# A change to a kernel

A Trainium2 kernel in Tile. Each change is traced through the code before it is run; then its result is given, and at the end why.

## The inputs

From the reference program:

~~~python
D_MODEL = 1024
BATCH = 1
SEQ = 1024
DEPTH = 1
GLA_HEADS = 4
GLA_DK = D_MODEL // (2 * GLA_HEADS)
GLA_DV = D_MODEL // GLA_HEADS
GLA_RANK = 16
GLA_TAU = 16.0
GLA_CHUNK = 64
MLSTM_HEADS = 4
MLSTM_INNER = D_MODEL
MLSTM_DH = MLSTM_INNER // MLSTM_HEADS
MLSTM_CONV = 4
MLSTM_BLOCK = 4
MLSTM_NBLK = MLSTM_INNER // MLSTM_BLOCK
MLSTM_CHUNK = 64
FOX_HEADS = 8
FOX_DH = D_MODEL // FOX_HEADS
FOX_QBLOCK = 128
N_BRANCH = 3
D_FF = ((8 * D_MODEL // 3 + 255) // 256) * 256
FFN_CONV = 3
EPS = 1e-6
IN_SPLITS = (
    GLA_HEADS * GLA_DK, GLA_HEADS * GLA_DK, GLA_HEADS * GLA_DV, GLA_RANK, GLA_HEADS * GLA_DV,
    MLSTM_INNER, MLSTM_INNER,
    FOX_HEADS * FOX_DH, FOX_HEADS * FOX_DH, FOX_HEADS * FOX_DH, FOX_HEADS, FOX_HEADS * FOX_DH,
    N_BRANCH * D_MODEL,
)
N_IN = sum(IN_SPLITS)
kernel_name = 'hybrid_gla_mlstm_fox_convffn'
_first_inputs = setup_inputs
_narrow_inputs = setup_inputs
~~~

The reference program's inputs, by name, type and shape:

~~~text
x: float32 [1, 1024, 1024]
norm_mix: float32 [1, 1024]
w_in: float32 [1, 1024, 12312]
b_gate: float32 [1, 3, 1024]
gla_w_lr: float32 [1, 16, 512]
gla_b_lr: float32 [1, 512]
gla_norm: float32 [1, 1024]
mlstm_conv_w: float32 [1, 4, 1024]
mlstm_conv_b: float32 [1, 1024]
mlstm_wq: float32 [1, 256, 4, 4]
mlstm_wk: float32 [1, 256, 4, 4]
mlstm_wv: float32 [1, 256, 4, 4]
mlstm_w_i: float32 [1, 3072, 4]
mlstm_b_i: float32 [1, 4]
mlstm_w_f: float32 [1, 3072, 4]
mlstm_b_f: float32 [1, 4]
mlstm_skip: float32 [1, 1024]
mlstm_norm: float32 [1, 1024]
fox_b_f: float32 [1, 8]
w_branch: float32 [1, 3, 1024, 1024]
w_out: float32 [1, 1024, 1024]
norm_ffn: float32 [1, 1024]
ffn_w_up: float32 [1, 1024, 5632]
ffn_conv_w: float32 [1, 3, 5632]
ffn_conv_b: float32 [1, 5632]
ffn_w_down: float32 [1, 2816, 1024]
norm_final: float32 [1024]
~~~

## The kernel

This version passes the check below. Parts that the changes do not touch are left out, as marked.

~~~python
from contextlib import ExitStack
import concourse.bass as bass
import concourse.tile as tile
from concourse import mybir
F32 = mybir.dt.float32
F32R = mybir.dt.float32r
BF16 = mybir.dt.bfloat16
I32 = mybir.dt.int32
AF = mybir.ActivationFunctionType
ALU = mybir.AluOpType
PSUM = bass.MemoryType.PSUM
P = 128
T = 1024
D = 1024
KT = 8
NFF = 22
# ... lines 17 to 20 left out
for _name, _count in (
    ("nm", 8), ("nf", 8), ("bg", 24), ("blr", 4), ("gn", 8), ("cw", 32), ("cb", 8),
    ("sk", 8), ("mn", 8), ("fw", 132), ("fb", 44), ("gb", 1), ("fxb", 1),
):
    COLS[_name] = _n
# ... lines 26 to 35 stand in the diff
        self.written = set()
        self.const = ctx.enter_context(tc.tile_pool(name="const", bufs=1))
        self.dram = ctx.enter_context(tc.tile_pool(name="dram", bufs=1, space=bass.MemoryType.DRAM))
        self.psa = ctx.enter_context(tc.tile_pool(name="psa", bufs=4, space=PSUM))
        self.psg = ctx.enter_context(tc.tile_pool(name="psg", bufs=4, space=PSUM))
        self.big = ctx.enter_context(tc.tile_pool(name="big", bufs=1, reuse_waits="tile"))
        self.swp = ctx.enter_context(tc.tile_pool(name="swp", bufs=1, reuse_waits="tile"))
    def setup(self):
# ... lines 44 to 53 left out
        self.hb = c.tile([P, 24], F32, name="hb")
        nc.vector.tensor_scalar(self.hb, self.col("bg", 0, 24), 0.5, None, op0=ALU.mult)
# ... lines 56 to 61 left out
        else:
            self.y_d = self.dram.tile([3, KT, P, T], F32, name="y_d")
        self.g_d = self.dram.tile([24, P, T], F32, name="g_d")
# ... lines 65 to 69 left out
        self.x2_d = self.dram.tile([8, P, D], F32, name="x2_d")
# ... lines 71 to 76 left out
    def pg(self):
        return self.psg.tile([P, 512], F32, tag="s", name="pg")
    def slot(self, i, shape, dt, name):
        return self.big.tile(shape, dt, tag=f"b{i}", name=name)
    def pa(self):
        return self.psa.tile([P, 512], F32, tag="a", name="pa")
    def mm(self, out, lhsT, rhs, start, stop, skip=False):
        self.nc.tensor.matmul(out, lhsT=lhsT, rhs=rhs, start=start, stop=stop, skip_group_check=skip)
    def tr(self, out, in_):
        k = in_.shape[0]
        self.nc.tensor.transpose(out=out, in_=in_, identity=self.ident[:k, :k])
    def split(self, src, hi, lo, eng=None):
# ... lines 89 to 134 stand in the diff
                if 2 * h + m not in self.xms:
# ... lines 136 to 164 stand in the diff
        sm = pool.tile([P, 3], F32, tag="sm", name="sm", bufs=4)
        if vec:
            nc.vector.tensor_tensor_reduce(out=junk, in0=x, in1=x, scale=1.0, scalar=0.0, op0=ALU.mult,
                                           op1=ALU.add, accum_out=sm[:, 0:1])
        else:
            nc.scalar.activation(junk, x, AF.Square, accum_out=sm[:, 0:1])
        self.rsqrt(sm[:, 2:3], sm[:, 0:1], 1.0 / D, sm[:, 1:2], 1)
# ... lines 172 to 174 left out
    def turn4(self, xs, k):
        ps = self.pa()
        for i, x in enumerate(xs):
# ... lines 178 to 195 left out
    def put(self, xc, n, i, src, base, eng=None):
        t = self.slot(base[n] + i, [P, 2, 512], F32R, f"x{n}_{i}")
        self.split(src, t[:, 0, :], t[:, 1, :], eng)
        xc.setdefault(n, {})[i] = (t[:, 0, :], t[:, 1, :])
    def blocks1(self, xs, b, pool, gain, xc, base, qpool, qtag):
        nc = self.nc
        t1, b22 = [], []
        for i in range(4):
            ps = self.turn4(xs, i)
            t = pool.tile([P, 512], F32, tag="xs", name="t1", bufs=4)
            nc.vector.scalar_tensor_tensor(out=t, in0=ps, scalar=self.col(gain, i), in1=b[i],
                                           op0=ALU.mult, op1=ALU.subtract)
            t1.append(t)
            self.put(xc, 5, i, t, base)
        yield
        for i in range(4):
            ps = self.turn4(xs, 4 + i)
            q = qpool.tile([P, 512], F32, tag=qtag(i), name=f"b22_{i}")
            nc.scalar.activation(q, ps, AF.Copy, scale=self.col(gain, 4 + i))
            b22.append(q)
            nc.vector.tensor_tensor(out=t1[i], in0=q, in1=t1[i], op=ALU.subtract)
# ... lines 217 to 227 stand in the diff
            self.put(xc, 4, i, b[4 + i], base)
        yield
    def start(self, pool, xc, stream):
        xs = []
        def load(tt):
            x = pool.tile([P, D], F32, tag="x", name="x", bufs=4)
            self.nc.sync.dma_start(out=x, in_=self.a["x"][tt * P:(tt + 1) * P, :])
            return x
        xs = [load(tt) for tt in range(4)]
        self.setup()
        xs = [self.norm(x, pool, i % 2) for i, x in enumerate(xs)]
        b = self.blocks0(xs, pool, "nm")
        xs = [load(tt) for tt in range(4, 8)]
        for i in range(4):
            self.put(xc, 1, i, b[i], MAP_IN)
        next(stream)
# ... lines 244 to 252 stand in the diff
        wm = pool.tile([P, 8, 40], F32, name="wm")
        nc.sync.dma_start(out=wm, in_=self.a["w_misc"])
        wh = pool.tile([P, 8, 40], F32R, name="wmh")
        wl = pool.tile([P, 8, 40], F32R, name="wml")
        self.split(wm, wh, wl)
        glr = pool.tile([16, T], F32, name="glr")
        z = pool.tile([8, T], F32, name="fxz")
        e = pool.tile([8, T], F32, name="fxe")
        for hf in range(2):
            sl = slice(512 * hf, 512 * hf + 512)
            parts = [(n, 4 * kh) for n, kh in (((1, 0), (2, 1)), ((1, 0), (5, 0), (3, 1)))[hf]]
            ps = self.pa()
            for m, (n, k0) in enumerate(parts):
                for i in range(4):
                    xh, xl = xc[n][i]
                    k = k0 + i
                    first, last = m == 0 and i == 0, m == len(parts) - 1 and i == 3
# ... lines 270 to 287 left out
    def mx_post(self, mp, gx, pre):
# ... lines 289 to 307 left out
        for h in range(4):
            bd = mp.tile([P, 2, 2, P], F32, tag="th", name="bd")
# ... lines 310 to 315 left out
            for jj in range(2):
# ... lines 317 to 323 left out
                acc = mp.tile([P, T], F32, tag="acc", name="acc", bufs=2)
# ... lines 325 to 346 left out
                for hf in (1, 0):
                    sl = slice(hf * 512, hf * 512 + 512)
                    th = mp.tile([P, 512], F32, tag="th", name="th")
# ... lines 350 to 380 left out
        gp = mp.tile([40, 512], F32, name="gp")
# ... lines 382 to 407 left out
        ps = self.pa()
# ... lines 409 to 450 left out
        def split2(src, name, bufs, eng=None):
# ... lines 452 to 455 left out
        def load(g):
            h, c = divmod(g, 8)
            qks[g] = qk = pool.tile([P, 4, P], F32, tag="qk", name="qk", bufs=2)
            nc.sync.dma_start(out=qk, in_=self.qk_d[h, c])
            mw = pool.tile([P, 2, P], F32, tag="mw", name="mw", bufs=3)
            nc.sync.dma_start(out=mw, in_=mw_d[c, h].partition_broadcast(P))
            va = pool.tile([P, 258], F32, tag="va", name="va", bufs=3)
            nc.sync.dma_start(out=va, in_=self.mv_d[h, :, c, :])
            mb = mw[:, 0, :]
            nc.gpsimd.tensor_tensor(out=mb, in0=mb, in1=self.mposT, op=ALU.add)
            nc.scalar.activation(mb, mb, AF.Exp, scale=-1.0, bias=rcols[:, 0, c * 4 + h:c * 4 + h + 1])
            mbs[g] = mw
            vas[g] = va
# ... lines 469 to 485 left out
                kh = pool.tile([P, 256], F32R, tag="kh", name="kh", bufs=2)
# ... lines 487 to 568 left out
        side = []
# ... lines 570 to 588 left out
    def tick(self, side):
        for g in list(side):
            if next(g, self) is self:
                side.remove(g)
# ... lines 593 to 604 left out
        def split2(src, name, bufs, eng=None):
# ... lines 606 to 660 left out
        def prep(g):
            qi, ki, dec, _ = halves[g // 4]
            c = g % 4
            t0 = slice(c * P, c * P + 64)
            t1 = slice(c * P + 64, (c + 1) * P)
            kms[g] = km = pool.tile([P, P], F32, tag="km", name="km", bufs=2)
            nc.gpsimd.tensor_scalar(km[:, 0:64], ki[:, t0], dec[:, c, 0:1], None, op0=ALU.mult)
            nc.gpsimd.tensor_copy(out=km[:, 64:128], in_=ki[:, t1])
            if g % 8:
                qx = pool.tile([P, P], F32, tag="qx", name="qx", bufs=2)
                nc.gpsimd.tensor_copy(out=qx[:, 0:64], in_=qi[:, t0])
                nc.gpsimd.tensor_scalar(qx[:, 64:128], qi[:, t1], dec[:, c, 0:1], None, op0=ALU.mult)
                qxs[g] = split2(qx, "qx", 3)
            if g % 8 < 7:
                kss[g] = ks = pool.tile([P, P], F32, tag="ks", name="ks", bufs=2)
                nc.vector.tensor_scalar(ks, km, dec[:, c, 1:2], None, op0=ALU.mult)
# ... lines 677 to 740 left out
        side = [values(0)]
        for _ in prologue(0):
# ... lines 743 to 771 left out
    def fox(self, pool):
        nc = self.nc
        sc = float(128 ** -0.5)
# ... lines 775 to 779 left out
            kh = pool.tile([P, T], F32R, tag="kh", name="kh")
# ... lines 781 to 816 left out
        def probs(u, g):
# ... lines 818 to 831 left out
            for s0 in range(0, n, 512):
# ... lines 833 to 844 left out
                for dst, add in parts:
# ... lines 846 to 848 left out
                    last = sm[:, ns:ns + 1]
# ... lines 850 to 856 left out
        def turn(u, c):
            h, p = u
            hi = pool.tile([P, 2, 256], F32R, tag="pth", name="pth", bufs=2)
            lo = pool.tile([P, 2, 256], F32R, tag="ptl", name="ptl", bufs=2)
# ... lines 861 to 874 left out
        def mix(u, c):
            h, p = u
            vh, vl = vals[h]
            hi, lo = pts.pop((u, c))
# ... lines 879 to 894 left out
        side = []
# ... lines 896 to 906 left out
        for n, u in enumerate(units):
            h, p = u
            nxt = units[n + 1] if n + 1 < len(units) else None
            off = 2 if p == 3 else 0
            steps = max(p + 2, 3)
            for i in range(steps):
                if p == 3 and h < 7:
                    if i == 0:
                        load_k(h + 1)
                    if i == 3:
                        side.append(load_v(h + 1))
# ... lines 918 to 922 left out
                if nxt and off <= i < off + 2:
                    probs(nxt, i - off)
                    if i == off + 1 and n + 2 < len(units):
                        load_q(units[n + 2])
                self.tick(side)
                yield
# ... lines 929 to 935 stand in the diff
        bs = [load(0, i, 0) for i in range(n)]
        for i in range(n):
# ... lines 938 to 950 stand in the diff
            eng.tensor_tensor(out=ts[i], in0=b22, in1=ts[i], op=ALU.subtract)
# ... lines 952 to 957 stand in the diff
        yield
        for i in range(n):
            self.put(xc, 3, i, load(1, i, 1), base)
        yield
        for i in range(n):
            b = load(1, i, 0)
# ... lines 964 to 972 stand in the diff
            nc.sync.dma_start(out=th, in_=self.g_d[8 * b + j][:, sl])
            if y is not None:
                t = pool.tile([P, 512], F32, tag="mt", name="mt", bufs=2)
                nc.vector.tensor_tensor(out=t, in0=x, in1=y, op=ALU.add)
                x = t
            o = mg[j][:, sl]
# ... lines 979 to 985 stand in the diff
            mh[j] = self.slot(2 * j, [P, T], F32R, f"mh{j}")
            ml[j] = self.slot(2 * j + 1, [P, T], F32R, f"ml{j}")
            for hf in range(2):
                sl = slice(512 * hf, 512 * hf + 512)
# ... lines 990 to 1007 stand in the diff
    def prod(self, bank, w, x, start):
        wh, wl = w
        n = len(x)
        for k in range(n):
            ks = slice(k * P, (k + 1) * P)
            xh, xl = x[k]
# ... lines 1014 to 1077 stand in the diff
            dst = outs(m)[:, 512 * hf:512 * hf + 512]
            if y is None:
                nc.scalar.copy(out=dst, in_=x)
            else:
                nc.vector.tensor_tensor(out=dst, in0=x, in1=y, op=ALU.add)
        return post
    def to_dram(self, kinds):
        nc, st = self.nc, self.stp
        def post(m, hf, x, y):
            kind, dst, arg = kinds[m]
            sl = slice(512 * hf, 512 * hf + 512)
            t = st.tile([P, 512], F32, tag="st", name="st", bufs=4)
            src = x
            if y is not None:
                nc.vector.tensor_tensor(out=t, in0=x, in1=y, op=ALU.add)
                src = t
            if kind == "raw":
                if y is None:
                    nc.scalar.copy(out=t, in_=x)
            elif kind == "tanh":
                if arg is None:
                    nc.scalar.activation(t, src, AF.Tanh, scale=0.5)
                else:
                    nc.scalar.activation(t, src, AF.Tanh, scale=0.5, bias=arg)
            elif kind == "silu":
                th = st.tile([P, 512], F32, tag="sth", name="sth", bufs=1)
                nc.scalar.activation(th, src, AF.Tanh, scale=0.5)
                nc.vector.scalar_tensor_tensor(out=t, in0=th, scalar=1.0, in1=src, op0=ALU.add, op1=ALU.mult)
            nc.sync.dma_start(out=dst[:, sl], in_=t)
        return post
    def out_mm(self, ps, mh, ml, us, th, i, ks):
        ts_ = slice(th * 512 + i * P, th * 512 + (i + 1) * P)
        for k in ks:
            wh, wl = us[k // 2]
            ws = slice((k % 2) * 256, (k % 2) * 256 + 256)
# ... lines 1113 to 1116 left out
    def out_half(self, th, pool, mh, ml, xs):
        nc, a = self.nc, self.a
        sms = []
        for i in range(4):
# ... lines 1121 to 1124 left out
            sms.append(pool.tile([P, 8], F32, tag="sm", name="sm", bufs=8))
        for q in range(4):
            sl = slice(q * 256, q * 256 + 256)
            us = self.unit(a["w_out"][2 * q], "wo") + self.unit(a["w_out"][2 * q + 1], "wo")
            first = th == 0 and q == 0
            ps = [(self.pa if first else self.pg)()[:, 0:256] for _ in range(4)]
            for ks in ((range(6), range(6, 8)) if first else ()):
                for i in range(4):
                    self.out_mm(ps[i], mh, ml, us, th, i, ks)
            for i in range(4):
                if not first:
                    self.out_mm(ps[i], mh, ml, us, th, i, range(KT))
                x, sm = xs[i], sms[i]
                nc.vector.tensor_tensor(out=x[:, sl], in0=x[:, sl], in1=ps[i], op=ALU.add)
                junk = pool.tile([P, 256], F32, tag="xs", name="junk", bufs=4)
                nc.scalar.activation(junk, x[:, sl], AF.Square, accum_out=sm[:, q:q + 1])
                if q == 3:
                    nc.sync.dma_start(out=self.x2_d[4 * th + i], in_=x)
                    nc.vector.tensor_reduce(out=sm[:, 4:5], in_=sm[:, 0:4], axis=mybir.AxisListType.X, op=ALU.add)
# ... lines 1144 to 1192 stand in the diff
        sm = pool.tile([P, 3], F32, tag="fsm", name="fsm", bufs=3)
        nc.scalar.activation(junk, x, AF.Square, accum_out=sm[:, 0:1])
        self.rsqrt(sm[:, 2:3], sm[:, 0:1], 1.0 / D, sm[:, 1:2], 1)
        nc.vector.scalar_tensor_tensor(out=x, in0=x, scalar=sm[:, 2:3], in1=nfin, op0=ALU.mult, op1=ALU.mult)
# ... lines 1197 to 1218 stand in the diff
            rp = rows.enter_context(pool("mrow"))
            rcols = rp.tile([P, 3, 32], F32, name="rcols")
            decb = rp.tile([P, 32], F32, name="decb")
            mw_d = k.dram.tile([8, 4, 2, P], F32, name="mw_d")
            gx = rp.tile([P, 8, 8], F32, name="gx")
            mxs = top.enter_context(ExitStack())
            k.mp = mxs.enter_context(pool("mx"))
            def mixers():
                pre = k.pa()
                yield from k.mx_post(k.mp, gx, pre)
                mxs.close()
                with pool("mg") as mp:
                    yield from k.mgate(mp, gx, pre, rcols, decb, mw_d)
                    yield from k.misc(mp, xc)
                with pool("mh") as hp:
                    yield from k.mlstm(hp, rcols, decb, mw_d)
                rows.close()
                with pool("gla") as gp:
                    yield from k.gla(gp)
# ... lines 1238 to 1279 stand in the diff
                pass
            b = k.blocks0(xs, hp, "nf")
            for n in (1, 2):
                for i in range(4):
                    k.put(xc, n, i, b[i + 4 * (n - 1)], MAP_FF)
# ... lines 1285 to 1338 stand in the diff
    f = np.float32
    def kmajor(w, kt):
        return w.reshape(kt, P, w.shape[1]).transpose(1, 0, 2).reshape(P, kt * w.shape[1])
    win = g["w_in"][0]
    units = []
    def fm(c0):
        units.append(kmajor(win[:, c0:c0 + P], 8))
    def tok(w, c0, out):
        for i in range(2):
            out.append(kmajor(w[512 * i:512 * i + 512, c0:c0 + 256], 4))
    misc = np.zeros((D, 40), f)
# ... lines 1350 to 1377 left out
    def put(name, v, i=0):
        v = v.reshape(-1, P)
        cols[:, COLS[name] + i:COLS[name] + i + v.shape[0]] = v.T
# ... lines 1381 to 1399 left out
    up = np.tril(np.ones((P, P), bool), -1)
# ... lines 1401 to 1405 left out
    def bd(w):
# ... lines 1407 to 1436 left out
~~~

## The check

Each version is built for the chip and then run in the instruction-level simulator with its race detector on. The run must end, and the outputs must be finite and agree with the reference within bounds. A version can fail by a data race, a semaphore race, a deadlock, NaN or inf, wrong values, a read of memory that it has not written, or a refusal by the build. The simulator fills memory that was never written with NaN and refuses most reads of bytes that still belong to an earlier tile. Tile gives a tile its slot at its first write; tiles of one tag take their slots in the order in which the code first writes them, while other ready work may be reordered; a deadlock over slots is found when the kernel is built. The race detector takes semaphore waits and drains, with what follows from them, as order. Queue order serves between TensorE's matmuls and transposes, except in the row-tile case below; on another engine it does not order a compute instruction's write after an earlier compute instruction's read, whatever the distance. It also counts as data races, when nothing orders them, two engines on one PSUM bank and 32-partition quadrant, reads included; two matmuls from different row tiles of one tiling mode into one bank and quadrant; and two Pool instructions in which different Q7 cores both read or both write the same 16 partitions, the cores being counted from each operand's start partition. A wait on an engine's compute instruction covers its earlier compute instructions. Most reads of SBUF or PSUM bytes last written under another tensor's name are refused, padding included.

## Change 1, to the kernel above

~~~diff
--- before.py
+++ after.py
@@ -26,10 +26,46 @@
     _n += _count
 NCOLS = _n
 U_MX, U_MZ, U_GLA, U_FOX, U_GATE = 0, 8, 16, 40, 72
-MAP_IN = {1: 0, 5: 4, 2: 8, 6: 12, 7: 16, 3: 20, 4: 24}
-MAP_FF = {1: 16, 5: 20, 2: 24, 6: 0, 3: 4, 7: 8, 4: 12}
-MAP_DN = {1: 16, 5: 20, 2: 24, 6: 0, 7: 8, 3: 4, 4: 12}
+MAP_IN = {1: 0, 5: 4, 6: 8, 2: 12, 7: 16, 3: 20, 4: 24}
+MAP_FF = {1: 16, 2: 20, 5: 24, 6: 0, 7: 4, 3: 8, 4: 12}
 DN_CHUNKS = (6, 8, 8)
+class Job:
+    def __init__(self, src1, src2, xc, post, name, nk=4, done=None, wide=False, acc=None):
+        self.src, self.xc, self.post, self.name, self.nk = (src1, src2), xc, post, name, nk
+        self.done, self.wide, self.acc = done, wide, acc
+        self.raw, self.w, self.after = None, {}, {}
+def products(jobs, lead=0):
+    prev = None
+    head = []
+    for n, j in enumerate(jobs):
+        if n < lead:
+            head.append(j)
+            yield j, 1
+            yield j, 2
+            if n < lead - 1:
+                continue
+            for i, h in enumerate(head):
+                yield h, 5
+                if i:
+                    yield head[i - 1], 3
+                yield h, 6
+                if i:
+                    yield head[i - 1], 4
+                yield h, 7
+            prev = j
+            continue
+        yield j, 1
+        yield j, 5
+        if prev is not None:
+            yield prev, 3
+        yield j, 6
+        if prev is not None:
+            yield prev, 4
+        yield j, 2
+        yield j, 7
+        prev = j
+    yield prev, 3
+    yield prev, 4
 class Kern:
     def __init__(self, ctx, tc, a):
         self.ctx, self.tc, self.nc, self.a = ctx, tc, tc.nc, a
@@ -89,46 +125,35 @@
         self.nc.scalar.copy(out=hi, in_=src)
         (eng or self.nc.vector).tensor_tensor(out=lo, in0=src, in1=hi.bitcast(F32), op=ALU.subtract)
     def unit(self, src, name="w"):
-        raw = self.swp.tile([P, T], F32, tag="raw", name=f"{name}_raw", bufs=3)
+        raw = self.swp.tile([P, T], F32, tag="raw", name=f"{name}_raw", bufs=4)
         self.nc.sync.dma_start(out=raw, in_=src)
         out = []
         for i in range(2):
-            hi = self.swp.tile([P, 512], F32R, tag="sh", name=f"{name}h", bufs=5)
-            lo = self.swp.tile([P, 512], F32R, tag="sl", name=f"{name}l", bufs=5)
+            hi = self.swp.tile([P, 512], F32R, tag="sh", name=f"{name}h", bufs=4)
+            lo = self.swp.tile([P, 512], F32R, tag="sl", name=f"{name}l", bufs=4)
             self.split(raw[:, 512 * i:512 * i + 512], hi, lo)
             out.append((hi, lo))
         return out
-    def gemm(self, src, xh, xl, name="w"):
-        w = self.unit(src, name)
-        ps = [self.pg() for _ in range(2)]
-        for k in range(KT):
-            wh, wl = w[k // 4]
-            ks = slice((k % 4) * P, (k % 4) * P + P)
-            for n, (w_, x) in enumerate(((wh, xh[k]), (wh, xl[k]), (wl, xh[k]))):
-                for hf in range(2):
-                    self.mm(ps[hf], w_[:, ks], x[:, hf * 512:hf * 512 + 512],
-                            start=(k == 0 and n == 0), stop=(k == KT - 1 and n == 2))
-        return ps
     def rsqrt(self, out, ss, scale, tmp, n):
         nc = self.nc
         nc.vector.tensor_scalar(tmp, ss, scale, EPS, op0=ALU.mult, op1=ALU.add)
         nc.gpsimd.tensor_tensor(out=out, in0=tmp, in1=self.mhalf[:, :n], op=ALU.pow)
-    def pair(self, u, xc, kinds, name, keys, early=False):
+    def pair(self, u, xc, kinds, name, keys):
         w = self.a["w_in"]
-        yield from self.strassen(w[u], w[u + 1], xc, self.to_dram(kinds), name, None, early)
-        self.written.update(keys)
+        return Job(w[u], w[u + 1], xc, self.to_dram(kinds), name, done=lambda: self.written.update(keys))
     def stream(self, xc):
         def gla(h, part):
             u0 = U_GLA + 6 * h
             if part == 0:
-                yield from self.pair(u0, xc, [("raw", self.gq_d[h], None), ("raw", self.gk_d[h], None)], "gqk",
-                                     [("gq", h), ("gk", h)], h == 0)
+                yield self.pair(u0, xc, [("raw", self.gq_d[h], None), ("raw", self.gk_d[h], None)], "gqk",
+                                [("gq", h), ("gk", h)])
             else:
-                yield from self.pair(u0 + 2, xc, [("raw", self.gv_d[2 * h + i], None) for i in range(2)], "gv",
-                                     [("gv", 2 * h), ("gv", 2 * h + 1)])
-                yield from self.pair(u0 + 4, xc, [("silu", self.r_d[2 * h + i], None) for i in range(2)], "gr",
-                                     [("gr", 2 * h), ("gr", 2 * h + 1)])
+                yield self.pair(u0 + 2, xc, [("raw", self.gv_d[2 * h + i], None) for i in range(2)], "gv",
+                                [("gv", 2 * h), ("gv", 2 * h + 1)])
+                yield self.pair(u0 + 4, xc, [("silu", self.r_d[2 * h + i], None) for i in range(2)], "gr",
+                                [("gr", 2 * h), ("gr", 2 * h + 1)])
         yield from gla(0, 0)
+        yield from gla(1, 0)
         self.xms = {}
         for h in range(4):
             def dst(m, h=h):
@@ -136,29 +161,25 @@
                     self.xms[2 * h + m] = self.mp.tile([P, T], F32, tag="xm", name="xm", bufs=3)
                 return self.xms[2 * h + m]
             w = self.a["w_in"]
-            yield from self.strassen(w[U_MX + 2 * h], w[U_MX + 2 * h + 1], xc, self.to_tiles(dst), "mx")
-            self.written.update([("mx", 2 * h), ("mx", 2 * h + 1)])
+            yield Job(w[U_MX + 2 * h], w[U_MX + 2 * h + 1], xc, self.to_tiles(dst), "mx",
+                      done=lambda h=h: self.written.update([("mx", 2 * h), ("mx", 2 * h + 1)]))
         for h in range(4):
-            yield from self.pair(U_MZ + 2 * h, xc, [("silu", self.z_d[2 * h + i], None) for i in range(2)], "mz",
-                                 [("z", 2 * h), ("z", 2 * h + 1)])
+            yield self.pair(U_MZ + 2 * h, xc, [("silu", self.z_d[2 * h + i], None) for i in range(2)], "mz",
+                            [("z", 2 * h), ("z", 2 * h + 1)])
         for h in range(4):
-            if h:
+            if h > 1:
                 yield from gla(h, 0)
             yield from gla(h, 1)
         for h in range(8):
             u0 = U_FOX + 4 * h
-            yield from self.pair(u0, xc, [("raw", self.fq_d[h], None), ("raw", self.fk_d[h], None)], "fqk",
-                                 [("fq", h), ("fk", h)])
-            yield from self.pair(u0 + 2, xc, [("raw", self.fv_d[h], None), ("tanh", self.fo_d[h], None)], "fvo",
-                                 [("fv", h), ("fo", h)])
-        for m in range(0, 22, 2):
-            yield from self.pair(U_GATE + m, xc,
-                                 [("tanh", self.g_d[m + i], self.hb[:, m + i:m + i + 1]) for i in range(2)], "gate",
-                                 [("g", m), ("g", m + 1)])
-    def last_pair(self, xc):
-        m = 22
-        yield from self.pair(U_GATE + m, xc,
-                             [("tanh", self.g_d[m + i], self.hb[:, m + i:m + i + 1]) for i in range(2)], "gate", [])
+            yield self.pair(u0, xc, [("raw", self.fq_d[h], None), ("raw", self.fk_d[h], None)], "fqk",
+                            [("fq", h), ("fk", h)])
+            yield self.pair(u0 + 2, xc, [("raw", self.fv_d[h], None), ("tanh", self.fo_d[h], None)], "fvo",
+                            [("fv", h), ("fo", h)])
+        for m in range(0, 24, 2):
+            yield self.pair(U_GATE + m, xc,
+                            [("tanh", self.g_d[m + i], self.hb[:, m + i:m + i + 1]) for i in range(2)], "gate",
+                            [("g", m), ("g", m + 1)])
     def norm(self, x, pool, vec):
         nc = self.nc
         junk = pool.tile([P, D], BF16, tag="xs", name="junk", bufs=4)
@@ -217,11 +238,11 @@
             self.put(xc, 6, i, t1[i], base)
         yield
         for i in range(4):
-            self.put(xc, 3, i, b22[i], base)
-        yield
-        for i in range(4):
             nc.gpsimd.tensor_tensor(out=b[i], in0=t1[i], in1=b[i], op=ALU.subtract)
             self.put(xc, 7, i, b[i], base)
+        yield
+        for i in range(4):
+            self.put(xc, 3, i, b22[i], base)
         yield
         for i in range(4):
             nc.gpsimd.tensor_tensor(out=b[4 + i], in0=b[4 + i], in1=t1[i], op=ALU.subtract)
@@ -244,9 +265,10 @@
         xs = [self.norm(x, pool, i % 2) for i, x in enumerate(xs)]
         for i in range(4):
             self.put(xc, 2, i, b[4 + i], MAP_IN, self.nc.gpsimd if i < 2 else None)
+        for _ in range(3):
+            next(stream)
         for n, _ in enumerate(self.blocks1(xs, b, pool, "nm", xc, MAP_IN, pool, lambda i: f"q{i}")):
-            next(stream)
-            if n == 0:
+            for _ in range(1 if n < 2 else 2):
                 next(stream)
     def misc(self, pool, xc):
         nc = self.nc
@@ -929,7 +951,7 @@
     def combos(self, pool, n, block, xc, base, eng):
         nc = self.nc
         def load(kh, i, hf):
-            t = pool.tile([P, 512], F32, tag="yb", name="yb", bufs=5)
+            t = pool.tile([P, 512], F32, tag="yb", name="yb", bufs=4)
             nc.sync.dma_start(out=t, in_=block(kh, i, hf))
             return t
         ts = [None] * n
@@ -938,13 +960,10 @@
             self.put(xc, 1, i, bs[i], base)
         yield
         for i in range(n):
-            b12 = load(0, i, 1)
             ts[i] = pool.tile([P, 512], F32, tag=f"T{i}", name="T")
-            eng.tensor_tensor(out=ts[i], in0=b12, in1=bs[i], op=ALU.subtract)
+            nc.sync.dma_start(out=ts[i], in_=block(0, i, 1))
+            eng.tensor_tensor(out=ts[i], in0=ts[i], in1=bs[i], op=ALU.subtract)
             self.put(xc, 5, i, ts[i], base)
-        yield
-        for i in range(n):
-            self.put(xc, 2, i, load(1, i, 0), base)
         yield
         for i in range(n):
             b22 = load(1, i, 1)
@@ -952,6 +971,9 @@
             self.put(xc, 6, i, ts[i], base)
         yield
         for i in range(n):
+            self.put(xc, 2, i, load(1, i, 0), base)
+        yield
+        for i in range(n):
             b = load(0, i, 0)
             eng.tensor_tensor(out=b, in0=ts[i], in1=b, op=ALU.subtract)
             self.put(xc, 7, i, b, base)
@@ -964,9 +986,10 @@
             eng.tensor_tensor(out=b, in0=b, in1=ts[i], op=ALU.subtract)
             self.put(xc, 4, i, b, base)
         yield
-    def merge_pair(self, pool, n, b, p, mg, xc):
+    def merge_job(self, env, n, b, p, xc):
         nc, a = self.nc, self.a
         def post(m, hf, x, y):
+            pool, mg = env["pool"], env["mg"]
             j = 2 * p + m
             sl = slice(512 * hf, 512 * hf + 512)
             th = pool.tile([P, 512], F32, tag="gth", name="gth", bufs=2)
@@ -979,7 +1002,7 @@
             nc.vector.scalar_tensor_tensor(out=th if n else o, in0=th, scalar=1.0, in1=x, op0=ALU.add, op1=ALU.mult)
             if n:
                 nc.gpsimd.tensor_tensor(out=o, in0=o, in1=th, op=ALU.add)
-        return self.strassen(a["w_br"][8 * b + 2 * p], a["w_br"][8 * b + 2 * p + 1], xc, post, "br")
+        return Job(a["w_br"][8 * b + 2 * p], a["w_br"][8 * b + 2 * p + 1], xc, post, "br", wide=True)
     def merged_split(self, mg, js, mh, ml):
         nc = self.nc
         for j in js:
@@ -990,18 +1013,9 @@
                 nc.scalar.activation(mh[j][:, sl], mg[j][:, sl], AF.Copy, scale=0.5)
                 nc.vector.scalar_tensor_tensor(out=ml[j][:, sl], in0=mg[j][:, sl], scalar=0.5,
                                                in1=mh[j][:, sl].bitcast(F32), op0=ALU.mult, op1=ALU.subtract)
-    def strassen_lead(self, src, xc, post, s1, name="w"):
-        nc, wp = self.nc, self.swp
-        r = wp.tile([P, T], F32, tag="raw", name=f"{name}_raw", bufs=3)
-        nc.sync.dma_start(out=r, in_=src)
-        ba = self.pg()
-        self.prod(ba, self.wsplit(r[:, 0:512], "a11"), xc[1], True)
-        nc.scalar.copy(out=s1, in_=ba)
-        self.prod(ba, self.wsplit(r[:, 512:1024], "a12"), xc[2], False)
-        post(0, 0, ba, None)
     def wsplit(self, a, nm):
-        hi = self.swp.tile([P, 512], F32R, tag="sh", name=f"{nm}h", bufs=5)
-        lo = self.swp.tile([P, 512], F32R, tag="sl", name=f"{nm}l", bufs=5)
+        hi = self.swp.tile([P, 512], F32R, tag="sh", name=f"{nm}h", bufs=4)
+        lo = self.swp.tile([P, 512], F32R, tag="sl", name=f"{nm}l", bufs=4)
         n = a.shape[1]
         self.split(a, hi[:, 0:n], lo[:, 0:n])
         return hi, lo
@@ -1014,64 +1028,100 @@
             self.mm(bank, wh[:, ks], xh, start and k == 0, False, True)
             self.mm(bank, wh[:, ks], xl, False, False, True)
             self.mm(bank, wl[:, ks], xh, False, k == n - 1, True)
-    def strassen(self, src1, src2, xc, post, name="w", s1=None, early=False, nk=4):
-        nc, wp = self.nc, self.swp
-        H = P * nk
+    def load_w(self, job):
+        H = P * job.nk
         raw = []
-        for s in (src1, src2):
-            r = wp.tile([P, T], F32, tag="raw", name=f"{name}_raw", bufs=3)
-            nc.sync.dma_start(out=r[:, 0:2 * H] if len(s.shape) == 2 else
-                              r[:, 0:2 * H].rearrange("p (j t) -> p j t", t=P), in_=s)
+        for src in job.src:
+            r = self.swp.tile([P, T], F32, tag="raw", name=f"{job.name}_raw", bufs=4)
+            self.nc.sync.dma_start(out=r[:, 0:2 * H] if len(src.shape) == 2 else
+                                   r[:, 0:2 * H].rearrange("p (j t) -> p j t", t=P), in_=src)
             raw.append(r)
-        a11, a12, a21, a22 = (raw[i][:, H * k:H * k + H] for i in range(2) for k in range(2))
-        lead = s1 is not None
+        job.raw = [raw[i][:, H * k:H * k + H] for i in range(2) for k in range(2)]
+    def prep(self, job, p):
+        a11, a12, a21, a22 = job.raw
+        H = P * job.nk
         def comb(a, b, op, nm):
-            t = wp.tile([P, 512], F32, tag="ws", name=nm, bufs=3)[:, 0:H]
-            nc.gpsimd.tensor_tensor(out=t, in0=a, in1=b, op=op)
+            t = self.swp.tile([P, 512], F32, tag="ws", name=nm, bufs=3)[:, 0:H]
+            self.nc.gpsimd.tensor_tensor(out=t, in0=a, in1=b, op=op)
             return t
-        def keep(bank, nm):
-            t = wp.tile([P, 512], F32, tag="sc", name=nm, bufs=4)
-            nc.scalar.copy(out=t, in_=bank)
+        if p == 1:
+            src = a11
+        elif p == 2:
+            src = a12
+        elif p == 4:
+            src = a22
+        elif p == 5:
+            src = job.sum1 = comb(a21, a22, ALU.add, "sum1")
+        elif p == 6:
+            src = job.sum2 = comb(job.sum1, a11, ALU.subtract, "sum2")
+        elif p == 7:
+            src = comb(a11, a21, ALU.subtract, "sum3")
+        else:
+            src = comb(a12, job.sum2, ALU.subtract, "sum4")
+        job.w[p] = self.wsplit(src, f"w{p}")
+    def compute(self, job, p):
+        nc, post, acc = self.nc, job.post, job.acc
+        x = job.xc[p]
+        def bank():
+            return self.pa() if job.wide else self.pg()
+        def keep(b, nm):
+            t = self.swp.tile([P, 512], F32, tag="sc", name=nm, bufs=4)
+            nc.scalar.copy(out=t, in_=b)
             return t
-        if not lead:
-            ba = self.pg()
-            self.prod(ba, self.wsplit(a11, "a11"), xc[1], True)
-            s1 = keep(ba, "s1")
-            yield
-        bc = self.pg()
-        sum1 = comb(a21, a22, ALU.add, "sum1")
-        self.prod(bc, self.wsplit(sum1, "sum1"), xc[5], True)
-        s5 = keep(bc, "s5")
-        yield
-        if not lead:
-            self.prod(ba, self.wsplit(a12, "a12"), xc[2], False)
-            post(0, 0, ba, None)
-            yield
-        bb = self.pg()
-        sum2 = comb(sum1, a11, ALU.subtract, "sum2")
-        self.prod(bb, self.wsplit(sum2, "sum2"), xc[6], True)
-        nc.vector.tensor_tensor(out=s1, in0=s1, in1=bb, op=ALU.add)
-        yield
-        def p3():
-            sum4 = comb(a12, sum2, ALU.subtract, "sum4")
-            self.prod(bc, self.wsplit(sum4, "sum4"), xc[3], False)
-            post(0, 1, s1, bc)
-        if early:
-            p3()
-            yield
-        bd = self.pg()
-        sum3 = comb(a11, a21, ALU.subtract, "sum3")
-        self.prod(bd, self.wsplit(sum3, "sum3"), xc[7], True)
-        s7 = keep(bd, "s7")
-        nc.gpsimd.tensor_tensor(out=s7, in0=s5, in1=s7, op=ALU.add)
-        yield
-        if not early:
-            p3()
-            yield
-        self.prod(bd, self.wsplit(a22, "a22"), xc[4], False)
-        post(1, 1, s1, s7)
-        post(1, 0, s1, bd)
-        yield
+        if p == 1:
+            job.x = self.pg()
+        elif p == 5:
+            job.z = bank()
+        elif p == 2:
+            job.y = bank()
+        b = {1: "x", 6: "x", 7: "x", 4: "x", 5: "z", 3: "z", 2: "y"}[p]
+        b = getattr(job, b)
+        self.prod(b, job.w.pop(p), x, p in (1, 5, 2))
+        if acc is not None:
+            if p == 1 or p == 2:
+                acc(0, 0, b)
+            elif p == 6 or p == 3:
+                acc(0, 1, b)
+            elif p == 7:
+                acc(1, 1, job.z)
+                acc(1, 1, b)
+            elif p == 4:
+                acc(1, 0, b)
+        elif p == 1:
+            job.s1 = keep(b, "s1")
+        elif p == 5:
+            job.s5 = keep(b, "s5")
+        elif p == 6:
+            job.u2 = keep(b, "u2")
+        elif p == 2:
+            post(0, 0, job.s1, b)
+        elif p == 3:
+            post(0, 1, job.u2, b)
+        elif p == 7:
+            post(1, 1, job.s5, b)
+        elif p == 4:
+            post(1, 0, b, None)
+        if p == 4 and job.done is not None:
+            job.done()
+        for f in job.after.get(p, ()):
+            f()
+    def gemms(self, jobs, lead=0):
+        seq = products(jobs, lead)
+        due = []
+        while True:
+            while len(due) <= AHEAD:
+                nxt = next(seq, None)
+                if nxt is None:
+                    break
+                job, p = nxt
+                if job.raw is None:
+                    self.load_w(job)
+                self.prep(job, p)
+                due.append(nxt)
+            if not due:
+                return
+            self.compute(*due.pop(0))
+            yield
     def to_tiles(self, outs):
         nc = self.nc
         def post(m, hf, x, y):
@@ -1144,49 +1194,46 @@
                     self.rsqrt(sm[:, 6:7], sm[:, 4:5], 1.0 / D, sm[:, 5:6], 1)
                     nc.vector.tensor_scalar(x, x, sm[:, 6:7], None, op0=ALU.mult)
             yield
-    def ffn_up(self, pool, xc, leads):
+    def ffn_jobs(self, xc, tiles, bg):
         nc, a = self.nc, self.a
-        for j in range(NFF):
-            yield
-            ua = pool.tile([P, T], F32, tag="u", name="ua", bufs=4)
-            ug = pool.tile([P, T], F32, tag="u", name="ug", bufs=4)
-            s1 = None
-            if j < len(leads):
-                s1, c11 = leads[j]
-                nc.vector.tensor_copy(out=ua[:, 0:512], in_=c11)
-            for _ in self.strassen(a["w_up"][j], a["w_up"][NFF + j], xc, self.to_tiles(lambda m: (ua, ug)[m]), "up", s1,
-                                   j == 0):
-                if j == NFF - 1:
-                    yield
+        def act(j, pool, ua, ug):
             cs = []
             for u, m in ((ua, j), (ug, NFF + j)):
-                c = pool.tile([P, T], F32, tag="c", name="c", bufs=4)
+                c = pool().tile([P, T], F32, tag="c", name="c", bufs=3)
                 nc.scalar.activation(c, u, AF.Identity, scale=self.col("fw", 88 + m), bias=self.col("fb", m))
+                yield
                 for tap in range(2):
                     s = 2 - tap
                     nc.vector.scalar_tensor_tensor(out=c[:, s:], in0=u[:, :T - s], scalar=self.col("fw", 44 * tap + m),
                                                    in1=c[:, s:], op0=ALU.mult, op1=ALU.add)
+                    yield
                 cs.append(c)
             ca, cg = cs
-            th = pool.tile([P, T], F32, tag="fth", name="fth", bufs=1)
+            th = pool().tile([P, T], F32, tag="fth", name="fth", bufs=1)
             nc.scalar.activation(th, cg, AF.Tanh, scale=0.5)
+            yield
             nc.vector.scalar_tensor_tensor(out=cg, in0=th, scalar=1.0, in1=cg, op0=ALU.add, op1=ALU.mult)
+            yield
             nc.vector.scalar_tensor_tensor(out=ca, in0=cg, scalar=0.5, in1=ca, op0=ALU.mult, op1=ALU.mult)
             nc.sync.dma_start(out=self.f_d[j], in_=ca)
-    def down_pair(self, p, k0, nk, acc, xc):
+            yield
+        for j in range(NFF):
+            us = {}
+            def dst(m, j=j, us=us):
+                if m not in us:
+                    us[m] = tiles(j, m)
+                return us[m]
+            def done(j=j, us=us):
+                bg.append(act(j, lambda: tiles.pool, us[0], us[1]))
+            yield Job(a["w_up"][j], a["w_up"][NFF + j], xc, self.to_tiles(dst), "up", done=done, wide=True)
+    def down_job(self, p, k0, nk, acc, xc):
         nc = self.nc
-        def post(m, hf, x, y):
+        def add(m, hf, b):
             o = acc[2 * p + m][:, 512 * hf:512 * hf + 512]
-            if y is None:
-                nc.vector.tensor_tensor(out=o, in0=o, in1=x, op=ALU.add)
-            else:
-                last = k0 + nk == NFF
-                eng = nc.vector if last or y.tensor.name.startswith("pg") else nc.gpsimd
-                eng.tensor_tensor(out=o, in0=o, in1=y, op=ALU.add)
-                (nc.vector if last else nc.gpsimd).tensor_tensor(out=o, in0=o, in1=x, op=ALU.add)
+            nc.vector.tensor_tensor(out=o, in0=o, in1=b, op=ALU.add)
         src = [self.f_d[k0:k0 + nk, :, (2 * p + m) * P:(2 * p + m + 1) * P].rearrange("j p t -> p j t")
                for m in range(2)]
-        return self.strassen(src[0], src[1], xc, post, "dn", nk=nk // 2)
+        return Job(src[0], src[1], xc, None, "dn", nk=nk // 2, wide=True, acc=add)
     def finish(self, pool, x, tt, nfin):
         nc = self.nc
         junk = pool.tile([P, D], BF16, tag="junk", name="junk")
@@ -1197,22 +1244,53 @@
         nc.sync.dma_start(out=self.a["out"][tt * P:(tt + 1) * P, :], in_=x)
 LEADS = 2
 PRO = 1
-FIN = 3
-LAGD = 6
-LAG = 6
 RATE = 10
 MLX = 3
 NX = 110
+AHEAD = 2
+ORDER = (1, 5, 6, 2, 7, 3, 4)
 def body(tc, stop=None, **a):
     def pool(name, side=None, **kw):
         return tc.tile_pool(name=name, bufs=1, side=side, reuse_waits="tile", **kw)
+    def hook(job, gen):
+        for p in ORDER:
+            job.after.setdefault(p, []).append(lambda: next(gen))
     with ExitStack() as ctx:
         k = Kern(ctx, tc, a)
         stage = ctx.enter_context(ExitStack())
+        right = ctx.enter_context(ExitStack())
+        order = (1, 0, 2)
+        xc = {}
+        xcs = [{} for _ in order]
+        mrg = {}
+        def merge_combos(b, dst):
+            return k.combos(mrg["pool"], 4, lambda kh, i, hf: k.y_d[b, 4 * kh + i][:, 512 * hf:512 * hf + 512], dst,
+                            MAP_IN, k.nc.vector)
+        last_in = []
+        def all_jobs():
+            prev = None
+            for job in k.stream(xc):
+                prev = job
+                yield job
+            for n, b in enumerate(order):
+                prev_last = prev
+                jobs = [k.merge_job(mrg, n, b, p, xcs[n]) for p in range(4)]
+                last_in.append((prev_last, n, b))
+                for job in jobs:
+                    prev = job
+                    yield job
+        mh, ml = {}, {}
+        def watched():
+            jobs = list(all_jobs())
+            for last, n, b in last_in:
+                hook(last, Lazy(lambda b=b, n=n: merge_combos(b, xcs[n])))
+            for i, p in enumerate((1, 5, 2)):
+                jobs[-1].after.setdefault(p, []).append(
+                    lambda i=i: k.merged_split(mrg["mg"], (2 * i, 2 * i + 1), mh, ml))
+            yield from jobs
         with ExitStack() as top:
             k.stp = stage.enter_context(pool("stp", side="right"))
-            xc = {}
-            stream = k.stream(xc)
+            stream = k.gemms(watched(), LEADS)
             with pool("start") as sp:
                 k.start(sp, xc, stream)
             rows = top.enter_context(ExitStack())
@@ -1238,42 +1316,57 @@
                 with pool("fox") as fp:
                     yield from k.fox(fp)
             mix = mixers()
-            for n, _ in enumerate(stream):
+            for n in range(12, 12 + 7 * 45):
+                next(stream)
                 next(mix, None)
                 if n >= NX and n % RATE == RATE - 1 or n >= 300:
                     next(mix, None)
             for _ in mix:
                 pass
-        right = ctx.enter_context(ExitStack())
-        mh, ml = {}, {}
-        order = (1, 0, 2)
         with pool("mrg") as gp:
-            def merge_combos(b, dst):
-                return k.combos(gp, 4, lambda kh, i, hf: k.y_d[b, 4 * kh + i][:, 512 * hf:512 * hf + 512], dst, MAP_IN,
-                                k.nc.vector)
-            xcs = [{} for _ in order]
-            due = [(28 * n + i + LAG, n) for n in range(3) for i in range(7)]
-            gens = [merge_combos(b, xcs[n]) for n, b in enumerate(order)]
-            clock = [0]
-            def tick():
-                while due and due[0][0] <= clock[0]:
-                    next(gens[due.pop(0)[1]])
-                clock[0] += 1
-            for _ in k.last_pair(xc):
-                tick()
+            mrg["pool"] = gp
+            while ("g", 23) not in k.written:
+                next(stream)
             stage.close()
             gr = right.enter_context(pool("mg", side="right"))
-            mg = [gr.tile([P, T], F32, name=f"mg{j}") for j in range(8)]
-            for n, b in enumerate(order):
-                for p in range(4):
-                    for i, _ in enumerate(k.merge_pair(gp, n, b, p, mg, xcs[n])):
-                        tick()
-                        if n == 2 and p == 3 and i < 3:
-                            k.merged_split(mg, (2 * i, 2 * i + 1), mh, ml)
+            mrg["mg"] = mg = [gr.tile([P, T], F32, name=f"mg{j}") for j in range(8)]
+            for _ in stream:
+                pass
             k.merged_split(mg, (6, 7), mh, ml)
         right.close()
-        xc, leads = {}, []
+        xc = {}
         lp = right.enter_context(pool("lead", side="right"))
+        bg = []
+        class Tiles:
+            pool = None
+            def __call__(self, j, m):
+                if m == 0 and j < LEADS:
+                    return lp.tile([P, T], F32, name=f"ua{j}")
+                return self.pool.tile([P, T], F32, tag="u", name="u", bufs=4)
+        tiles = Tiles()
+        chunks, k0 = [], 0
+        for nk in DN_CHUNKS:
+            chunks.append((k0, nk))
+            k0 += nk
+        xcs = [{} for _ in chunks]
+        acc, dn = [], {}
+        def down_combos(c, dst):
+            k0, nk = chunks[c]
+            return k.combos(dn["pool"], nk // 2,
+                            lambda kh, i, hf: a["w_dn"][k0 + kh * (nk // 2) + i][:, 512 * hf:512 * hf + 512],
+                            dst, MAP_FF, k.nc.vector if c else k.nc.gpsimd)
+        def ffn():
+            jobs = list(k.ffn_jobs(xc, tiles, bg))
+            last = jobs[-1]
+            for c, (k0, nk) in enumerate(chunks):
+                hook(last, Lazy(lambda c=c: down_combos(c, xcs[c])))
+                for p in range(4):
+                    jobs.append(k.down_job(p, k0, nk, acc, xcs[c]))
+                    if c == len(chunks) - 1:
+                        jobs[-1].done = lambda p=p: dn["done"].extend((2 * p, 2 * p + 1))
+                last = jobs[-1]
+            return jobs
+        stream = k.gemms(ffn(), LEADS)
         with pool("oh") as hp:
             xs = []
             for _ in k.out_half(0, hp, mh, ml, xs):
@@ -1285,54 +1378,48 @@
             xs = []
             for _ in k.out_half(1, hp, mh, ml, xs):
                 pass
-            for j in range(LEADS):
-                s1 = lp.tile([P, 512], F32, name=f"s1_{j}")
-                c11 = lp.tile([P, 512], F32, name=f"c11_{j}")
-                def post(m, hf, x, y, c11=c11):
-                    k.nc.scalar.copy(out=c11, in_=x)
-                k.strassen_lead(a["w_up"][j], xc, post, s1, "up")
-                leads.append((s1, c11))
+            for _ in range(2 * LEADS):
+                next(stream)
             for _ in k.blocks1(xs, b, hp, "nf", xc, MAP_FF, hp, lambda i: f"q{i}"):
                 pass
+        def background():
+            for g in list(bg):
+                if next(g, bg) is bg:
+                    bg.remove(g)
+                    counts[0] += 1
+        counts = [0]
         with pool("ffn") as fp:
-            k0, chunks = 0, []
-            for nk in DN_CHUNKS:
-                chunks.append((k0, nk))
-                k0 += nk
-            def down_combos(c, dst):
-                k0, nk = chunks[c]
-                return k.combos(dp, nk // 2, lambda kh, i, hf: a["w_dn"][k0 + kh * (nk // 2) + i][:, 512 * hf:512 * hf + 512],
-                                dst, MAP_DN, k.nc.vector if c else k.nc.gpsimd)
-            clock, due, gens, xcs = [0], [], [], []
-            def tick():
-                while due and due[0][0] <= clock[0]:
-                    next(gens[due.pop(0)[1]])
-                clock[0] += 1
-            for j, _ in enumerate(k.ffn_up(fp, xc, leads)):
-                if j == LEADS:
+            tiles.pool = fp
+            while counts[0] < NFF:
+                if counts[0] == LEADS and "pool" not in dn:
                     right.close()
-                    dp = right.enter_context(pool("dn", side="right"))
-                    xcs = [{} for _ in chunks]
-                    gens = [down_combos(c, xcs[c]) for c in range(len(chunks))]
-                    due = [(28 * c + i + LAGD, c) for c in range(len(chunks)) for i in range(7)]
-                if j > NFF - 1:
-                    tick()
+                    dn["pool"] = right.enter_context(pool("dn", side="right"))
+                    for i in range(2):
+                        acc.append(dn["pool"].tile([P, D], F32, name=f"acc{i}"))
+                        k.nc.sync.dma_start(out=acc[i], in_=k.x2_d[i])
+                next(stream)
+                for _ in range(4 if counts[0] + len(bg) == NFF else 1):
+                    background()
         with pool("dn2") as ep:
             nfin = ep.tile([P, D], F32, name="nfin")
-            acc = []
-            for i in range(8):
+            for i in range(2, 8):
                 acc.append(ep.tile([P, D], F32, name=f"acc{i}"))
                 k.nc.sync.dma_start(out=acc[i], in_=k.x2_d[i])
             k.nc.sync.dma_start(out=nfin, in_=a["norm_final"].partition_broadcast(P))
-            for c, (k0, nk) in enumerate(chunks):
-                for p in range(4):
-                    for i, _ in enumerate(k.down_pair(p, k0, nk, acc, xcs[c])):
-                        tick()
-                        if c == 2 and p and i in (FIN, FIN + 1):
-                            n = 2 * p - 2 + i - FIN
-                            k.finish(ep, acc[n], n, nfin)
-            for n in (6, 7):
+            dn["done"] = []
+            for _ in stream:
+                if dn["done"]:
+                    n = dn["done"].pop(0)
+                    k.finish(ep, acc[n], n, nfin)
+            for n in dn["done"]:
                 k.finish(ep, acc[n], n, nfin)
+class Lazy:
+    def __init__(self, make):
+        self.make, self.gen = make, None
+    def __next__(self):
+        if self.gen is None:
+            self.gen = self.make()
+        return next(self.gen)
 def layout(inputs):
     import numpy as np
     g = {n: np.asarray(v) for n, v in inputs.items()}
~~~

### Trace

1. Hunks in order.
 - MAP_IN swaps 6 and 2. MAP_FF is reordered, MAP_DN goes. `Job` and `products` are new.
 - swp: "raw" bufs 3→4, "sh" and "sl" 5→4. `gemm` is removed.
 - `pair` and `stream` yield Jobs. GLA h=1 qk moves forward, `last_pair` is folded in.
 - `blocks1`: 7 now comes before 3. `start` issues 1+3+8 stream steps.
 - `combos`: "yb" 5→4, b12 is loaded straight into T, the order is 1,5,6,2,7,3,4.
 - `merge_job` replaces `merge_pair`.
 - `strassen` becomes `load_w`, `prep`, `compute`, `gemms`: banks x, z, y, tag "sc", tag "ws".
 - The FFN has Jobs plus background `act`, "c" 4→3. The down jobs add through `acc`.
 - `body`: hooks, Lazy, the mg, lead, dn and dn2 pools, acc0 and acc1 moved to dn.

2. Algebra. Before: C00=P1+P2, C01=P1+P6+P5+P3, C11=P1+P6+P5+P7, C10=P1+P6+P7+P4. Now bank x takes P1 (start), then 6, 7, 4. z takes 5, then 3. y takes 2. `post(0, 0, job.s1, b)` is P1+P2. `u2 = keep(b)` after 6 is P1+P6, and `post(0, 1, job.u2, b)` adds P5+P3. `post(1, 1, job.s5, b)` is P5+(P1+P6+P7). `post(1, 0, b, None)` is x after 4. All four match. In `acc` mode, `acc(1, 1, job.z)` runs at 7. Has 3 already entered z? `products` yields `prev, 3` only in the next job, or after the loop for the last one, so z is still P5.

3. Accumulate bits: `p in (1, 5, 2)` gives start to the first product of each bank, one group per bank. A later product without start adds where its own earlier matmul set the bit, as the Trainium skill's PSUM page states. Reads in between by ScalarE or VectorE leave the bits alone. Tile orders same-bank accesses.

4. PSUM count, non-wide. Lead: x0, y0, x1, y1, then z0 after y0 is read. x0, x1, z0, z1 makes 4, then 0:3 frees z0 and 0:4 frees x0. Middle job: x(prev), z(prev), x(j), z(j) = 4, and y(j) is first written after prev 3 and prev 4. It fits bufs=4. Wide jobs put z and y in psa: at most z(prev), z(j), or z(j), y(j).

5. Operands. to_dram and to_tiles see one SBUF and one PSUM input (s1, u2 or s5 with b), or PSUM alone. In the merge post with y None, `in1=x` is PSUM on VectorE, beside th in SBUF. GpSimd never gets a bank: the down adds are all `nc.vector`.

6. swp slots. "raw": prep(prev,4) precedes the next job's load, so 2+2=4. "sh"/"sl": two due plus the one in compute, 3 still to be read at most, within 4. "sc": s1, s5, u2(prev) = 3, then u2(j) after prev 3.
 "ws" has 3: at sum4 of the previous job, sum2(prev) and sum1(j) live and sum4 is the third. sum3(prev) is already released by its split. Would strict rotation put sum4 into the slot of sum2, which it reads? The sequence sum1, sum4, sum2, sum3, sum1', sum4' has sum2 three back, so rotation would lock. The allocator takes slots from a free pool, so the slot of sum3 or sum1 serves. This stays the most delicate slot count.

7. Start. Products: 0:1 | 0:2,1:1,1:2 | 0:5 | 0:6 | 0:7,1:5 | 0:3,1:6 | 0:4,1:7. `blocks1` delivers 5, 6, 7, 3, 4 before those, xc[1] comes before 0:1, and xc[2] before the next three. That is 12 steps. `watched` lists all jobs at the first `next(stream)`, after `setup()`, so hb exists, and stp is set.

8. Step count. Jobs: 2+4+4+10+16+12=48. Job j≥2 starts at 12+7(j-2), and job 47 at 327 = 12+7*45. So 47:1 runs only inside "mrg", with `mrg["pool"]` set. The hooks after 47:1,5,6,2,7,3,4 match the yields of `combos`. 48:1, 48:5 and 48:6 find their xcs[0] entries, the last after 47:5 and 47:6 fired. ("g",23) is written at 47:4, where the loop stops. The next compute is 48:2, the first merge post, and mg then exists.

9. Slots in "big". Each put into MAP_IN[p] follows the last use of xc[p] by the hooked job. misc reads xc inside mixers, drained earlier. Merged split on the last job: after 1, slots 0-3 (xc 1). After 5, slots 4-7. After 2, slots 8-11, which now hold xc 6, used before 2. Final js 6,7: slots 12-15 (xc 2). mg[4], mg[5] need job p=2's 3 and 4, both traced before the last job's 2.

10. combos: four yb hold bs, and b12 goes to T, so a fifth buffer is not needed. T is reused by the next generator after its step-4 reader.

11. FFN leads: 4 steps run 0:1,0:2,1:1,1:2, which only post m=0, taken from lp. `pool=None` is untouched. MAP_FF 1 and 2 are slots 16-23 while mh/ml hold 0-15. Weight preps further ahead read no xc.

12. Background. act makes 9 yields, 10 nexts. "c": the next act begins 7 nexts later (6 for the leads), so ca, cg, c' = 3, and its fourth next comes after ca's last read at next 9. "u": j's two plus j+1's two = 4, j's reads end by next 6. counts rises singly, so `counts[0] == LEADS` is met and lp closes after both lead acts.
 End: act 21 starts at the 21:4 step, 4+4+2 nexts finish it at step 22:7. Is acc[2] touched before dn2? The next compute is 23:1, after dn2 appends acc[2..7]. 22:1,5,6,2,7 use acc[0], acc[1]. f_d[0..5] are written long before job 22 loads, and later chunks after the acts are done.

13. Space. ffn 16384+12288+4096=32768, dn 8192+8192+8192=24576, sum 57344. Before, dn2 39008 (nfin, acc, junk, fsm) plus dn 18432 = 57440, and it built. swp is unchanged in sum (+4096, -4096), lead 8192 both ways. The new peak of these stages is 96 bytes below the old.

14. Finish. done at 4 of each last-chunk job comes after its 3. One pop per step, and the loop after the stream takes the rest: all eight are written.

15. mx tiles: "xm" bufs=3, and 3:7 now comes two steps after 2:4 marks xm0 written. The first write of xm3 may be traced before xm0's readers. Those readers do not need xm3, and other ready work can be reordered. The mx_post lines are left out, so only this much is settled.

16. Weighing: no printed line fails. The riskiest new access is sum4 of the previous job taking the third "ws" slot while it reads sum2, closed by prep(prev,7)'s `wsplit` releasing sum3. Next is the xm timing. The forecast is a pass, with slot deadlock as the leading alternative.

Verdict before the run: it passes the check (chance of passing: 77 in 100).

### Result

The version passed the check. It also gave the right result on a Trainium2 chip.

## Why change 1 passed

A near version deadlocked:

~~~text
DeadlockException: Deadlock detected!
Tile yb_15293 (needed by I-15294, InstDMACopy from kernel.py::955) is waiting for a slot of tag 'yb' (without tag= or offset=, a tile's tag is its name) of pool 'mrg' (bufs=4); all of that tag's slots are held by yb_15252, yb_15254, yb_15256, yb_15258.
Tile gth_15759 (needed by I-15760, InstDMACopy from kernel.py::996) is waiting for a slot of tag 'gth' (without tag= or offset=, a tile's tag is its name) of pool 'mrg' (bufs=2); all of that tag's slots are held by gth_15673, gth_15696.
[cut]
~~~

From that version to this one:

~~~diff
--- before.py
+++ after.py
@@ -961,7 +961,7 @@
         yield
         for i in range(n):
-            b12 = load(0, i, 1)
             ts[i] = pool.tile([P, 512], F32, tag=f"T{i}", name="T")
-            eng.tensor_tensor(out=ts[i], in0=b12, in1=bs[i], op=ALU.subtract)
+            nc.sync.dma_start(out=ts[i], in_=block(0, i, 1))
+            eng.tensor_tensor(out=ts[i], in0=ts[i], in1=bs[i], op=ALU.subtract)
             self.put(xc, 5, i, ts[i], base)
         yield
@@ -1285,5 +1285,5 @@
             for last, n, b in last_in:
                 hook(last, Lazy(lambda b=b, n=n: merge_combos(b, xcs[n])))
-            for i, p in enumerate((1, 5, 6)):
+            for i, p in enumerate((1, 5, 2)):
                 jobs[-1].after.setdefault(p, []).append(
                     lambda i=i: k.merged_split(mrg["mg"], (2 * i, 2 * i + 1), mh, ml))
~~~

The tightest place is step 5 of `combos`. `bs` keeps four "yb" tiles, and each `bs[i]` stays live until the subtraction that makes `ts[i]` has read it. With `bufs=4` there is no fifth slot. The passing version needs none: `nc.sync.dma_start(out=ts[i], in_=block(0, i, 1))` loads the block straight into tag `T{i}`. The subtraction then works in place and frees `bs[i]`, so later loads find slots. The other hunk mends a separate fault that the message does not report: product 4 of the job before the last is computed after the last job's product 6, so a split hooked after 6 would read `mg[5]` before its last addition. Hooked after 2, it reads the finished tile.

The near version wrote `b12 = load(0, i, 1)`, a fifth "yb" tile, before the subtraction that would free `bs[0]`. The message shows this: `yb_15293` waits while `yb_15252`, `yb_15254`, `yb_15256` and `yb_15258` hold all four slots, likely the four `bs` tiles. The load waits for `bs[0]`, and the release of `bs[0]` waits for a subtraction that needs the load. The `gth_15759` wait is likely a consequence, since merge posts need products of the blocked combos.

The kernel before the change used `b12` too, but its "yb" had `bufs=5`. The deciding rule comes from the code and the message: a tag with N slots cannot supply tile N+1 while N are held and each release waits, directly or through a later tile of the tag, for that tile.

The trace in hindsight. The forecast was right. Step 10 decided it: four "yb" slots hold `bs` and b12 goes to T.

Step 6 holds when its primes are read with care: at sum4' the live tiles are sum2 and sum1', while sum3 and the unprimed sum1 have had all their reads. A slot that either of them used can therefore serve. Step 16 ranks "ws" above "yb", where the near version broke.

Step 15 rested on left-out `mx_post` lines. The result settles its xm doubt and the "ws" doubt: neither tag deadlocks. The counts of 12 start steps, 48 jobs, step 327 and 57344 against 57440 bytes recount correctly.

To carry over. When a change lowers a tag's `bufs`, count the tiles of that tag still awaiting a read at each first write of another; if they fill every slot and no reader that would free one can run without the new tile, keep a further slot, for example, or take the new tile from another tag.
